# A change to a kernel

A Trainium2 kernel in raw Bass. Each change is traced through the code before it is run; then its result is given, and at the end why.

## The inputs

From the reference program:

~~~python
D_MODEL = 1024
BATCH = 1
SEQ = 128
DEPTH = 2
DEC_BATCH = 1
DEC_SEQ = 512
PAST_LEN = 128
GRID_W = 64
HEAD_DIM = 64
MIX_WIDTH = D_MODEL
GROUP_WIDTH = MIX_WIDTH // 4
N_HEADS_A = GROUP_WIDTH // HEAD_DIM
KV_HEADS_A = 2
Q_PER_KV = N_HEADS_A // KV_HEADS_A
N_HEADS_C = GROUP_WIDTH // HEAD_DIM
N_FOURIER_GROUPS = GROUP_WIDTH // HEAD_DIM
FOURIER_GROUP_DIM = HEAD_DIM
SHORT_CONV = 3
DELTA_CHUNK = 64
Q_BLOCK = 128
ROPE_THETA = 10000.0
D_FF = 2816
N_MOD = 9
EPS = 1e-6
SPLIT_SIZES = (N_HEADS_A * HEAD_DIM, KV_HEADS_A * HEAD_DIM, KV_HEADS_A * HEAD_DIM,
               GROUP_WIDTH, GROUP_WIDTH, GROUP_WIDTH,
               GROUP_WIDTH, GROUP_WIDTH, GROUP_WIDTH, GROUP_WIDTH,
               N_HEADS_C, N_HEADS_C, N_HEADS_C, N_HEADS_C,
               GROUP_WIDTH)
PROJ_WIDTH = sum(SPLIT_SIZES)
kernel_name = 'hybrid_diffusion_parallel_groups_step'
~~~

The reference program's inputs, by name, type and shape:

~~~text
x_prompt: float32 [1, 128, 1024]
x_sample: float32 [1, 512, 1024]
c: float32 [1, 1024]
cache_k: float32 [1, 2, 2, 128, 64]
cache_v: float32 [1, 2, 2, 128, 64]
state_delta: float32 [1, 2, 2, 4, 64, 64]
c_ctx: float32 [1024]
mod_w: float32 [2, 1024, 9216]
mod_b: float32 [2, 9216]
norm_ffn1: float32 [2, 1024]
norm_mix: float32 [2, 1024]
norm_ffn2: float32 [2, 1024]
ffn1_w1: float32 [2, 1024, 2816]
ffn1_w3: float32 [2, 1024, 2816]
ffn1_w2: float32 [2, 2816, 1024]
ffn2_w1: float32 [2, 1024, 2816]
ffn2_w3: float32 [2, 1024, 2816]
ffn2_w2: float32 [2, 2816, 1024]
w_in: float32 [2, 1024, 2576]
w_out: float32 [2, 1024, 1024]
q_norm: float32 [2, 64]
k_norm: float32 [2, 64]
conv_b_w: float32 [2, 3, 256]
conv_c_w: float32 [2, 3, 768]
delta_a_log: float32 [2, 2, 4]
delta_dt_bias: float32 [2, 2, 4]
delta_norm: float32 [2, 64]
final_norm: float32 [1024]
~~~

## The kernel

This version passes the check below. Parts that the changes do not touch are left out, as marked.

~~~python
from contextlib import ExitStack
import concourse.bass as bass
from concourse import mybir
F32 = mybir.dt.float32
F32R = mybir.dt.float32r
ALU = mybir.AluOpType
ACT = mybir.ActivationFunctionType
AX = mybir.AxisListType
P = 128
D = 1024
KC = D // P
DEPTH = 2
CTX, LAT = 128, 512
T = CTX + LAT
NT = T // P
FF = 2816
HEAD = 64
# ... lines 18 to 21 left out
BLK = 256
# ... lines 23 to 31 left out
C_QA, C_KA, C_VA, C_GB, C_GC, C_XB, C_QC, C_KC, C_VC, C_ZC, C_XD = 0, 2, 3, 4, 6, 8, 10, 12, 14, 16, 18
# ... lines 33 to 43 left out
T_TRI = T_NEG + 256
T_SUM = T_TRI + 256
T_BC = T_SUM + 98
T_ROT = T_BC + 7 * 128
T_IDC = T_ROT + 128
T_ALL = T_IDC + CELL
U_COS, U_SIN, U_DFT, U_CL, U_SL, U_CC, U_SCX = 0, 512, 1024, 1280, 1280 + 2048, 1280 + 4096, 1280 + 4096 + 128
# ... lines 51 to 64 left out
    def __init__(self, sem, per_layer, credit=0):
        self.sem, self.per_layer, self.credit = sem, per_layer, credit
    def at(self, layer, n):
        return layer * self.per_layer + (n + self.credit)
def build(nc, a, tables, mixer_tables, outs):
    with ExitStack() as ctx:
        ps_all = ctx.enter_context(nc.psum_tensor("ps", [P, 4096], F32))
        place = [((int(nc.sbuf_base) + 63) // 64) * 64]
        made = {}
        def at(name, cols, dt=F32, offset=None):
            off = place[0] if offset is None else offset
            t = nc.alloc_sbuf_tensor_at(name, [P, cols], dt, offset=off)
            if offset is None:
                place[0] = off + (cols * 4 + 31) // 32 * 32
            made[name] = off
            return t
        xT = at("xT", KC * T)[:].rearrange("p (c t) -> p c t", c=KC)
        hh = at("hh", KC * T, F32R)[:].rearrange("p (c t) -> p c t", c=KC)
        hl = at("hl", KC * T, F32R)[:].rearrange("p (c t) -> p c t", c=KC)
# ... lines 84 to 87 left out
        PT = PTt[:].rearrange("p (c t) -> p c t", c=21)
# ... lines 89 to 91 left out
        PS = PT[:, 20, :]
        tb = at("tb", T_ALL)[:]
# ... lines 94 to 101 left out
        ast = at("ast", 16)[:]
        gsm = at("gsm", 400)[:]
        adt = at("adt", 4)[:]
# ... lines 105 to 112 left out
        rrow = cv
        xcs = at("xcs", 5 * 256, F32, made["hh"] + 4 * T * 4)[:].rearrange("p (t n) -> p t n", t=5)
        kall = ar("kall", A0 + 1280, T)
        vtok = ar("vtok", A0 + 1920, 6 * 128).rearrange("p (t n) -> p t n", t=6)
        pexp = [ar(f"pexp{b}", (A0 + 2688, U_CL)[b], 2 * T).rearrange("p (g t) -> p g t", g=2) for b in range(2)]
        pTs = [ar(f"pTs{g}", (A0 + 3968, U_CL + 2 * T)[g], T).rearrange("p (k n) -> p k n", k=5) for g in range(2)]
# ... lines 119 to 142 left out
        def half(b):
            return slice(CELL * b, CELL * b + CELL)
        def delta_tiles(i):
            return (slice(0, P), slice(0, P)) if i == 0 else (slice(i * P, (i + 1) * P), slice((NT - i) * P, (NT - i + 1) * P))
        oC = PT[:, 0:2, :]
# ... lines 148 to 154 stand in the diff
        rt = PT[:, 10, :]
        ssum = PT[:, 20, :]
        t1 = PT[:, 8:10, :]
        mraw = [PTt[:, 12 * T + 2048 * m:12 * T + 2048 * (m + 1)].rearrange("p (k n) -> p k n", k=KC) for m in range(2)]
        mrow = PTt[:, 12 * T + 4096:12 * T + 5120].rearrange("p (m n) -> p m n", m=2)
# ... lines 160 to 166 stand in the diff
        mask = lambda d, lv: tcol(T_MASK + (d * LEVELS + lv) * CELL, CELL)
        idc = tcol(T_IDC, CELL)
        negm = lambda d: tcol(T_NEG + 128 * d)
        tri = lambda d: tcol(T_TRI + 128 * d)
        def bank(b, n=512, at=0):
            return ps_all[:, b * 512 + at:b * 512 + at + n]
        def pair(q):
            return ps_all[:, q * 1024 + 192:q * 1024 + 832]
        def cells(b, at, n=1):
# ... lines 176 to 179 left out
        def tiles5(b):
            return ps_all[:, b * 512 + 384:b * 512 + 1024].rearrange("p (t n) -> p t n", t=5)
# ... lines 182 to 185 left out
        def ev(name, per_layer, credit=0):
            return Event(S(name), per_layer, credit)
# ... lines 188 to 194 left out
        tables_in, masks_in, out_done, st_in = S("tables_in"), S("masks_in"), S("out_done"), S("st_in")
# ... lines 196 to 207 left out
        mt_in, dft_in, ft_in = ev("mt_in", 16 * 5), ev("dft_in", 16), ev("ft_in", 16)
        cv_ready, cv_used = ev("cv_ready", 6), ev("cv_used", 6)
        ob_ready, ob_hi = ev("ob_ready", 1), ev("ob_hi", 1)
        sq7_ready, nr_done, nq_ready, nrow_ready = (ev(n, 2) for n in ("sq7_ready", "nr_done", "nq_ready", "nrow_ready"))
        bc_done, bc_used = ev("bc_done", 9), ev("bc_used", 9)
        tr_done, tr_used, rot_done, roped = ev("tr_done", 1), ev("tr_used", 1), ev("rot_done", 3), ev("roped", 1)
        nmax_ready, p_exp, p_ready, pT_done, pT_used = (ev(n, 20) for n in ("nmax_ready", "p_exp", "p_ready", "pT_done", "pT_used"))
        s_done, pv_done, pv_used = ev("s_done", 10), ev("pv_done", 10), ev("pv_used", 10)
        f1_done, f1_used, f2_done, f_hi, f_lo = (ev(n, 2) for n in ("f1_done", "f1_used", "f2_done", "f_hi", "f_lo"))
# ... lines 217 to 223 stand in the diff
            ("y", LEVELS), ("ye", YE_TILE), ("p1", LEVELS - 1), ("kb", 1),
            ("wt", 2), ("wte", 2), ("vn", 1), ("vne", 1), ("os", 1), ("ose", 1))) for d in range(2)]
        st_out = ev("st_out", 16 * 4)
        oc_ready, oc_gate, oc_hi, oc_lo = ev("oc_ready", 1), ev("oc_gate", 1), ev("oc_hi", 1), ev("oc_lo", 1)
        kv_out = ev("kv_out", 32)
# ... lines 229 to 242 left out
        def settle(eng):
            eng.sem_inc(settled, 1)
        def raw_count(l, s, use, extra=0):
# ... lines 246 to 251 left out
        def _(sp):
            sp.dma_start(tb[:, 0:T_HEAD], tables[:, 0:T_HEAD]).then_inc(tables_in, 16)
# ... lines 254 to 281 left out
            for l in range(DEPTH):
# ... lines 283 to 299 left out
                for j in range(4):
# ... lines 301 to 303 left out
                    cols = wout[:, j * BLK:(j + 1) * BLK]
# ... lines 305 to 326 left out
        def _(pool):
# ... lines 328 to 342 left out
            def vectors(l):
# ... lines 344 to 350 left out
                for v, name in ((V_QN, "q_norm"), (V_KN, "k_norm"), (V_DN, "delta_norm")):
                    for g in range(2):
                        pool.dma_start(lrow[l][v:v + 1, g * HEAD:(g + 1) * HEAD], a[name][l:l + 1]).then_inc(vec_in[l], 16)
# ... lines 354 to 369 left out
            for l in range(DEPTH):
# ... lines 371 to 374 left out
                settle(pool)
                for lo, hi, there in ((U_DFT, U_CL, dft_in), (U_CL, U_ALL, ft_in), (0, U_DFT, mt_in)):
                    pool.dma_start(ub[:, lo:hi], mixer_tables[:, lo:hi]).then_inc(there.sem, 16)
# ... lines 378 to 383 stand in the diff
                pool.dma_start(vtok[:, 0, :].rearrange("p (h n) -> p h n", h=2),
                               a["cache_v"][0, one].rearrange("o h t n -> (o t) h n")).then_inc(mt_in.sem, 16)
                pool.wait_ge(tr_used.sem, tr_used.at(l, 1))
                settle(pool)
                pool.dma_start(outs[2][0, one].rearrange("o h t n -> (o t) h n"),
                               kct.rearrange("p (h n) -> p h n", h=2)).then_inc(kv_out.sem, 16)
                pool.dma_start(outs[3][0, one].rearrange("o h t n -> (o t) h n"),
                               vtok[:, 5, :].rearrange("p (h n) -> p h n", h=2)).then_inc(kv_out.sem, 16)
# ... lines 392 to 399 left out
                pool.drain().then_inc(oz_ready.sem, 1)
                pool.wait_ge(oz_ready.sem, oz_ready.at(l, 1))
                settle(pool)
                for c in range(2):
                    for g in range(2):
                        pool.dma_start(Slat[64 * g:64 * g + 64, :, c, 64 * g:64 * g + 64],
                                       a["state_delta"][0, one, :, 2 * c + g].rearrange("o d k v -> (o k) d v")).then_inc(st_in, 16)
# ... lines 407 to 429 left out
        def _(pe):
            def fp32(out, lhsT, rhs, start=True, stop=True, loose=False):
                return pe.matmul(out, lhsT, rhs, start=start, stop=stop, skip_group_check=loose)
# ... lines 433 to 560 left out
            for l in range(DEPTH):
# ... lines 562 to 585 left out
                def head_norm_rows(k, chunks):
                    pe.wait_ge(sq7_ready.sem, sq7_ready.at(l, k + 1))
                    for lo, hi in HALVES:
                        for c in range(chunks):
                            mm = fp32(pair(0)[0:14, lo:hi], tb[:, T_SUM + 14 * c:T_SUM + 14 * c + 14],
                                      (sq7 if k == 0 else PT[:, 4:6, :])[:, c, lo:hi], c == 0, c == chunks - 1)
                    mm.then_inc(nr_done.sem, 1)
                def head_norm_spread(k, chunks):
                    pe.wait_ge(nrow_ready.sem, nrow_ready.at(l, k + 1))
                    for c in range(chunks):
                        n = 7 * k + c
                        if c >= 2:
                            pe.wait_ge(bc_used.sem, bc_used.at(l, n - 1))
                        for lo, hi in HALVES:
                            mm = fp32(pair(c % 2)[:, lo:hi], tb[0:14, T_BC + 128 * c:T_BC + 128 * c + 128],
                                      rrow[0:14, 0, lo:hi] if k == 0 else PT[0:14, 8, lo:hi])
                        mm.then_inc(bc_done.sem, 1)
                def fourier_features(c):
                    if c:
                        pe.wait_ge(f_lo.sem, f_lo.at(l, c))
                    for t in range(NT):
                        mm = fp32(ps_all[:, 2816 + t * 256:2816 + (t + 1) * 256], PT[:, C_XD + c, t * P:(t + 1) * P], ub[:, U_DFT:U_DFT + 256])
                    mm.then_inc(f1_done.sem, 1)
                def fourier_tokens(c):
                    pe.wait_ge(f1_used.sem, f1_used.at(l, c + 1))
                    fp32(bank(4, 128, 384), xcs[:, 0, 0:128], ub[:, U_CC:U_CC + 128], True, False)
                    fp32(bank(4, 128, 384), xcs[:, 0, 128:256], ub[:, U_SCX:U_SCX + 128], False, True)
                    for t in range(1, NT):
                        for g in range(2):
                            u0 = (U_CL, U_SL)[g] + (t - 1) * 512
                            mm = fp32(bank(5), xcs[:, t, g * 128:(g + 1) * 128], ub[:, u0:u0 + 512], t == 1 and g == 0, t == NT - 1 and g == 1)
                    mm.then_inc(f2_done.sem, 1)
                pe.wait_ge(masks_in, 16)
                pe.wait_ge(proj_done.sem, proj_done.at(l, 1))
                if l + 1 < DEPTH:
                    pe.wait_ge(vec_in[l + 1], 16 * 12)
# ... lines 622 to 633 stand in the diff
                    pe.transpose(bank(0, 128, (t - 1) * 128), PT[:, C_VA, t * P:(t + 1) * P], ident)
                pe.transpose(bank(1, 128, 0), PT[:, C_VA, 0:P], ident)
# ... lines 636 to 643 stand in the diff
                    n, c = j // 2, j % 2
                    if j:
                        pe.wait_ge(p_exp.sem, p_exp.at(l, 2 * j))
                    for lo, hi in HALVES if n else ((0, P),):
                        for g in range(2):
                            r = half(g)
                            mm = fp32(pair(g)[:, lo:hi], PT[r, C_QA + c, n * P:(n + 1) * P],
                                      kall[r, lo:hi] if n else PT[r, C_KA, lo:hi])
# ... lines 652 to 658 stand in the diff
                    mm.then_inc(pT_done.sem, 1)
                def values(j):
                    keys = range(5) if j >= 2 else (0,)
# ... lines 662 to 704 stand in the diff
                    for h, g in QUADS:
                        r = half(g)
                        mm = fp32(cell(b, at, h, r), lhsT[r, h, :], rhs(r, h))
                    return mm
                def broadcasts(i, d):
                    e, cols, z = dv[d], delta_tiles(i)[d], next_bank(i, d)
                    if i and d == 1:
                        pe.wait_ge(dv[0]["lt"].sem, dv[0]["lt"].at(l, i + 1))
                    elif i:
# ... lines 714 to 725 stand in the diff
                    pe.wait_ge(e["diff"].sem, e["diff"].at(l, i + 1))
                    pe.wait_ge(e["staged"].sem, e["staged"].at(l, i + 1))
                    for h in range(4):
                        g, c = 64 * (h % 2), h // 2
                        kT = PT[g:g + 64, C_KC + c, cols]
                        fp32(bank(z + h % 2, P, c * P), kT, PT[g:g + 64, C_QC + c, cols])
                        mm = fp32(bank(z + h % 2, P, 256 + c * P), kT, b["kbT"][g:g + 64, c, :])
                    mm.then_inc(e["gram"].sem, 1)
# ... lines 734 to 800 left out
                def state_out(i):
                    St = Slat if i else Sctx
                    for d in range(2):
# ... lines 804 to 810 left out
                                     False, True, loose=True)
# ... lines 812 to 822 stand in the diff
                        first_turn(i + 1)
# ... lines 824 to 870 left out
        def _(act):
# ... lines 872 to 884 left out
            def norm(l, st):
                for c in range(KC):
                    act.wait_ge(t1_ready.sem, t1_ready.at(l, 8 * st + c + 1))
                    for s, lo, hi in STREAMS:
                        mm = act.activation(hh[:, c, lo:hi], t1[:, c % 2, lo:hi], ACT.Identity,
                                            bias=mods[l][:, 24 * st + c, s:s + 1])
# ... lines 891 to 895 left out
            def feed_forward(l, f, ahead=None):
# ... lines 897 to 905 left out
                def chunk(i, c, more, q=0, mod=False):
# ... lines 907 to 968 left out
            for l in range(DEPTH):
# ... lines 970 to 987 left out
                act.copy(PS[0:64, :], pair(2)[0:64, :]).then_inc(acc_used.sem, 1)
                act.drain().then_inc(acc_used.sem, 1)
                act.drain().then_inc(proj_done.sem, 1)
                def fourier_features(c):
                    act.wait_ge(f1_done.sem, f1_done.at(l, c + 1))
                    if c:
                        act.wait_ge(f2_done.sem, f2_done.at(l, c))
                    act.copy(xcs, ps_all[:, 2816:4096].rearrange("p (t n) -> p t n", t=5)).then_inc(f1_used.sem, 1)
                def fourier_tokens(c):
                    act.wait_ge(f2_done.sem, f2_done.at(l, c + 1))
                    act.copy(hh[:, 6 + c, :].rearrange("p (t n) -> p t n", t=5), tiles5(4)).then_inc(f_hi.sem, 1)
                for n in range(3):
                    act.activation(sq7[:, n, :], PT[:, NORMS[n], :], ACT.Square)
                for n in range(6):
# ... lines 1002 to 1006 left out
                    if n == 0:
# ... lines 1008 to 1028 stand in the diff
                        act.wait_ge(nmax_ready.sem, nmax_ready.at(l, 2 * j + g + 1))
                        a4 = 4 * (2 * (j % 2) + g)
                        act.activation(pexp[j % 2][:, g, 0:w], pair(g)[:, 0:w], ACT.Exp, bias=ast[:, a4 + 1:a4 + 2],
                                       scale=HEAD ** -0.5, accum_out=ast[:, a4 + 2:a4 + 3]).then_inc(p_exp.sem, 1)
                def turned(j):
# ... lines 1034 to 1036 left out
                    for g in range(2):
                        act.wait_ge(pT_done.sem, pT_done.at(l, 2 * j + g + 1))
                        act.copy(pTs[g][:, 0:w, :], tiles5(4 + 2 * g)[:, 0:w, :]).then_inc(pT_used.sem, 1)
                exps(0)
                for j in range(10):
# ... lines 1042 to 1065 stand in the diff
                    act.activation(b["E"], b["E"], ACT.Exp).then_inc(e["decay"].sem, 1)
                def levels(i):
                    for lv in range(1, LEVELS):
                        for d in range(2):
                            b, e = dd[d], dv[d]
                            act.wait_ge(e["y"].sem, e["y"].at(l, LEVELS * i + lv))
                            act.copy(b["Y"].rearrange("p (k g) t -> p k (g t)", k=2), cells(inverse_bank(d), 0)[:, 0]).then_inc(e["ye"].sem, 1)
# ... lines 1073 to 1077 left out
                def cross(i):
                    for d in range(2):
                        b, e = dd[d], dv[d]
                        act.wait_ge(e["y"].sem, e["y"].at(l, LEVELS * i + LEVELS))
                        act.copy(b["W"][half(1 - d)], hc(bank(out_bank(d), 256, 256)[half(1 - d), :])).then_inc(e["ye"].sem, 1)
                def corner(i):
                    for d in range(2):
                        b, e = dd[d], dv[d]
                        act.wait_ge(e["wt"].sem, e["wt"].at(l, 2 * i + 1))
                        act.mul(b["TF"][half(d), :, half(1 - d)], hc(bank(out_bank(d), 256)[half(d), :]), -1.0).then_inc(e["wte"].sem, 1)
# ... lines 1088 to 1092 left out
                def new_values(i):
                    for d in range(2):
# ... lines 1095 to 1102 stand in the diff
                corner(NT - 1)
                keys_in(NT - 1)
# ... lines 1105 to 1109 left out
                act.activation(PT[0:14, 9, :], pair(0)[0:14, :], ACT.Sqrt, bias=tb[0:14, T_SC + 1:T_SC + 2],
                               scale=1.0 / HEAD).then_inc(nq_ready.sem, 1)
                act.wait_ge(oc_gate.sem, oc_gate.at(l, 1))
                act.copy(hh[:, 4:6, :], oC).then_inc(oc_hi.sem, 1)
# ... lines 1114 to 1126 left out
        def _(ve):
# ... lines 1128 to 1266 left out
            for l in range(DEPTH):
# ... lines 1268 to 1291 left out
                def fourier_lo(c):
                    ve.wait_ge(f_hi.sem, f_hi.at(l, c + 1))
                    ve.tensor_tensor(hl[:, 6 + c, :].rearrange("p (t n) -> p t n", t=5), tiles5(4),
                                     hh[:, 6 + c, :].rearrange("p (t n) -> p t n", t=5).bitcast(F32), ALU.subtract).then_inc(f_lo.sem, 1)
                for n in range(6):
                    if n >= 2:
                        ve.wait_ge(cv_used.sem, cv_used.at(l, n - 1))
# ... lines 1299 to 1313 stand in the diff
                        v = V_QN if n < 2 else V_KN
                        i = ve.scalar_tensor_tensor(PT[:, c, :], PT[:, c, :], vcol[:, v:v + 1], pair(n % 2), ALU.mult, ALU.mult)
# ... lines 1316 to 1324 stand in the diff
                    ve.tensor_tensor(rtmp, bank((2, 3, 6)[n]), ub[:, U_SIN:U_SIN + 512], ALU.mult)
                    ve.tensor_tensor(PT[:, c, CTX:T], PT[:, c, CTX:T], ub[:, U_COS:U_COS + 512], ALU.mult)
                    ve.drain()
                    i = ve.tensor_tensor(kall[:, CTX:T] if c == C_KA else PT[:, c, CTX:T], PT[:, c, CTX:T], rtmp, ALU.add)
                    ve.drain()
                ve.drain().then_inc(roped.sem, 1)
                def peaks(j):
                    w = T if j >= 2 else P
                    ve.wait_ge(s_done.sem, s_done.at(l, j + 1))
                    for g in range(2):
                        a4 = 4 * (2 * (j % 2) + g)
# ... lines 1336 to 1386 stand in the diff
                cg = lambda x: x.rearrange("p (c g) t -> p c g t", c=2)
                def tile(i, d):
                    return 0 if i == 0 else (i, NT - i)[d]
                def col(k, i, d, h, p0=0, p1=P):
                    at = 40 * k + 8 * tile(i, d) + 4 * d + h
                    return gsm[p0:p1, at:at + 1]
                def staging(i, d):
                    b, e, cols = dd[d], dv[d], delta_tiles(i)[d]
# ... lines 1395 to 1400 left out
                    ve.tensor_tensor(b["qg"][i % 3], bb[:, 0], PT[:, C_QC:C_QC + 2, cols], ALU.mult).then_inc(e["staged"].sem, 1)
                def products(i, d):
                    b, e = dd[d], dv[d]
                    ve.wait_ge(e["decay"].sem, e["decay"].at(l, i + 1))
# ... lines 1405 to 1412 left out
                    ve.tensor_tensor(cg(b["X"][i % 2])[r], gram[r, 1, :, :, o], cg(b["E"])[r, :, :, o], ALU.mult).then_inc(e["lt"].sem, 1)
# ... lines 1414 to 1429 left out
                def levels(i):
                    for lv in range(1, LEVELS):
                        for d in range(2):
# ... lines 1433 to 1438 left out
                            else:
                                ve.tensor_tensor(hx(b["W"][half(d)]), hx(b["TJ"][half(d), 0]), cells(z, 128)[half(d), 0], ALU.subtract).then_inc(e["tt"].sem, 1)
# ... lines 1441 to 1450 left out
                def state_step(i):
                    St = Slat if i else Sctx
                    for d in range(2):
                        e, cols = dv[d], delta_tiles(i)[d]
                        ve.wait_ge(e["os"].sem, e["os"].at(l, i + 1))
                        ve.tensor_tensor(oC[:, :, cols], oC[:, :, cols], bank(out_bank(d), 256).rearrange("p (c t) -> p c t", c=2), ALU.add)
                        for c in range(2):
                            for g in range(2):
                                r = slice(64 * g, 64 * g + 64)
                                sv = St[r, d, c, r]
                                w = ve.scalar_tensor_tensor(sv, sv, col(G_EGL, i, d, 2 * c + g, 64 * g, 64 * g + 64),
                                                            bank(out_bank(d), 64, 256 + 128 * c + 64 * g)[r, :],
                                                            ALU.mult, ALU.add)
# ... lines 1464 to 1466 left out
                    staging(0, d)
# ... lines 1468 to 1473 stand in the diff
                        ve.drain()
# ... lines 1475 to 1479 left out
                ve.wait_ge(nq_ready.sem, nq_ready.at(l, 2))
                ve.reciprocal(PT[0:14, 8, :], PT[0:14, 9, :]).then_inc(nrow_ready.sem, 1)
                for c in range(2):
                    ve.wait_ge(bc_done.sem, bc_done.at(l, 8 + c))
                    ve.scalar_tensor_tensor(oC[:, c, :], oC[:, c, :], vcol[:, V_DN:V_DN + 1], pair(c % 2), ALU.mult, ALU.mult).then_inc(bc_used.sem, 1)
                ve.drain()
                ve.tensor_tensor(oC, oC, PT[:, C_ZC:C_ZC + 2, :], ALU.mult).then_inc(oc_gate.sem, 1)
                ve.wait_ge(oc_hi.sem, oc_hi.at(l, 1))
                ve.tensor_tensor(hl[:, 4:6, :], oC, hh[:, 4:6, :].bitcast(F32), ALU.subtract).then_inc(oc_lo.sem, 1)
# ... lines 1489 to 1506 left out
            for t in range(NT):
                ve.wait_ge(fin_t, t + 1)
                ve.tensor_scalar(fin_row[:, t, 0:512], bank(fin_bank(t, 0)), tok_inv[:, t:t + 1], None, ALU.mult).then_inc(fin_e, 1)
def out_residual(ve, l, j, residual, unit_done):
    s, use = (2, 0, 1, 2)[j], (3, 4, 4, 4)[j]
# ... lines 1512 to 1515 left out
def _tables():
    import numpy as np
    p = np.arange(P)
    tb = np.zeros((P, T_ALL))
# ... lines 1520 to 1530 left out
    tb[:, T_NEG + P:T_NEG + 2 * P] = np.where(i <= j, 0, -1e30)
    tb[:, T_TRI:T_TRI + P] = j <= i
    tb[:, T_TRI + P:T_TRI + 2 * P] = j >= i
    for c in range(7):
        for g in range(2):
# ... lines 1536 to 1541 stand in the diff
        for s in range(2):
            tb[32 * g + s, T_SEL + s] = 1
    q = HEAD // 4
# ... lines 1545 to 1595 left out
~~~

## The check

Each version is built for the chip and then run in the instruction-level simulator with its race detector on. The run must end, and the outputs must be finite and agree with the reference within bounds. A version can fail by a data race, a semaphore race, a deadlock, NaN or inf, wrong values, a read of memory that it has not written, or a refusal by the build. The simulator fills memory that was never written with NaN and refuses most reads of bytes that still belong to an earlier tile. The race detector takes semaphore waits and drains, with what follows from them, as order. Queue order serves between TensorE's matmuls and transposes, except in the row-tile case below; on another engine it does not order a compute instruction's write after an earlier compute instruction's read, whatever the distance. It also counts as data races, when nothing orders them, two engines on one PSUM bank and 32-partition quadrant, reads included; two matmuls from different row tiles of one tiling mode into one bank and quadrant; and two Pool instructions in which different Q7 cores both read or both write the same 16 partitions, the cores being counted from each operand's start partition. A wait on an engine's compute instruction covers its earlier compute instructions. Most reads of SBUF or PSUM bytes last written under another tensor's name are refused, padding included.

## Change 1, to the kernel above

~~~diff
--- before.py
+++ after.py
@@ -148,7 +148,9 @@
         ktok = PT[:, 4:6, :].rearrange("p c (t n) -> p c t n", t=NT)
         vtokc = PT[:, 6:8, :].rearrange("p c (t n) -> p c t n", t=NT)
         gcr = PT[0:8, 8, :]
-        er = PT[0:8, 9, :]
+        er = PT[64:72, 9, :]
+        br = PT[64:72, 20, :]
+        sg = PT[0:8, 9, :]
         Sctx = PT[:, 2, 0:512].rearrange("p (d c n) -> p d c n", d=2, c=2)
         Slat = PT[:, 3, 0:512].rearrange("p (d c n) -> p d c n", d=2, c=2)
         sqr = PT[:, 10:12, :]
@@ -160,7 +162,7 @@
         sil = PT[:, 8:10, :]
         gf = PT[:, 10:12, :]
         gk = lambda i: gsm[:, 40 * i:40 * i + 40].rearrange("p (t e) -> p t e", t=NT)
-        G_BETA, G_G, G_GC, G_EG, G_BG, G_KD, G_EGL, G_T = range(8)
+        G_BETA, G_G, G_GC, G_EG, G_BG, G_KD, G_EGL, G_T, G_ALL = range(9)
         def tcol(c, n=128):
             return tb[:, c:c + n]
         ident, ones = tcol(T_ID), tcol(T_ONE)
@@ -217,7 +219,7 @@
         e_rows, rows_ready, e_ln = ev("e_rows", 1), ev("rows_ready", 1), ev("e_ln", 1)
         sp_x = ev("sp_x", 1)
         gt_done, gt_used, gc_done, gc_ready, gexp_ready, gcol_ready = (ev(n, 1) for n in ("gt_done", "gt_used", "gc_done", "gc_ready", "gexp_ready", "gcol_ready"))
-        gr_done, gr_used, kv_done, kv_used = ev("gr_done", 1), ev("gr_used", 1), ev("kv_done", 4), ev("kv_used", 4)
+        gr_done, gr_used, kv_done, kv_used = ev("gr_done", 2), ev("gr_used", 2), ev("kv_done", 4), ev("kv_used", 4)
         oz_ready = ev("oz_ready", 1)
         dv = [dict((n, ev(f"{n}{d}", k * NT)) for n, k in (
             ("bcast", 1), ("diff", 1), ("decay", 1), ("staged", 1), ("gram", 1), ("lt", 1), ("bm", LEVELS), ("b1", 1), ("tt", TT_TILE),
@@ -378,6 +380,7 @@
                 for g, name in enumerate(("delta_a_log", "delta_dt_bias")):
                     pool.dma_start(adt[32:40, g:g + 1], a[name][one].rearrange("o d (h u) -> (o d h) u", u=1)).then_inc(mt_in.sem, 16)
                 pool.wait_ge(bc_used.sem, bc_used.at(l, 7))
+                pool.wait_ge(mt_in.sem, mt_in.at(l, 48))
                 settle(pool)
                 pool.dma_start(ckr.rearrange("p (h n) -> p h n", h=2),
                                a["cache_k"][0, one].rearrange("o h t n -> (o t) h n")).then_inc(mt_in.sem, 16)
@@ -622,12 +625,11 @@
                     pe.transpose(bank(2, 128), lrow[l + 1], ident).then_inc(vecT_done, 1)
                 pe.wait_ge(dft_in.sem, dft_in.at(l, 16))
                 fourier_features(0)
+                head_norm_rows(0, 7)
                 pe.wait_ge(ft_in.sem, ft_in.at(l, 16))
                 fourier_tokens(0)
-                head_norm_rows(0, 7)
+                head_norm_spread(0, 7)
                 fourier_features(1)
-                head_norm_spread(0, 7)
-                fourier_tokens(1)
                 pe.wait_ge(bc_used.sem, bc_used.at(l, 7))
                 pe.wait_ge(mt_in.sem, mt_in.at(l, 80))
                 for t in range(1, NT):
@@ -636,8 +638,16 @@
                 pe.transpose(bank(1, 128, 128), PT[:, C_KA, 0:P], ident)
                 pe.transpose(bank(1, 128, 256), ckr, ident).then_inc(tr_done.sem, 1)
                 for n, c in enumerate((C_QA, C_QA + 1, C_KA)):
+                    if n == 2:
+                        pe.wait_ge(f1_used.sem, f1_used.at(l, 2))
                     fp32(bank((2, 3, 6)[n]), tcol(T_ROT), PT[:, c, CTX:T]).then_inc(rot_done.sem, 1)
-                pe.wait_ge(f_lo.sem, f_lo.at(l, 2))
+                pe.wait_ge(rows_ready.sem, rows_ready.at(l, 1))
+                for t in range(NT):
+                    pe.transpose(bank(1, 8, 384 + 8 * t), PS[0:8, t * P:(t + 1) * P], ident[0:8, 0:8])
+                for t in range(NT):
+                    mm = pe.transpose(bank(7, 8, 8 * t), PS[32:40, t * P:(t + 1) * P], ident[32:40, 32:40])
+                mm.then_inc(gt_done.sem, 1)
+                fourier_tokens(1)
                 pe.wait_ge(roped.sem, roped.at(l, 1))
                 pe.wait_ge(tr_used.sem, tr_used.at(l, 1))
                 def scores(j):
@@ -652,7 +662,7 @@
                     mm.then_inc(s_done.sem, 1)
                 def turn(j, g):
                     pe.wait_ge(p_ready.sem, p_ready.at(l, 2 * j + g + 1))
-                    if j and g == 0:
+                    if j and g == 1:
                         pe.wait_ge(pv_used.sem, pv_used.at(l, j))
                     for t in range(5 if j >= 2 else 1):
                         mm = pe.transpose(tiles5(4 + 2 * g)[:, t, :], pexp[j % 2][:, g, t * P:(t + 1) * P], ident)
@@ -662,43 +672,45 @@
                     pe.wait_ge(pT_used.sem, pT_used.at(l, 2 * j + 2))
                     for t in keys:
                         for g in range(2):
-                            mm = fp32(bank(4, P)[half(g), :], vtok[:, t if j >= 2 else 5, half(g)], pTs[g][:, t, :], t == 0, t == keys[-1])
+                            mm = fp32(bank(6, P)[half(g), :], vtok[:, t if j >= 2 else 5, half(g)], pTs[g][:, t, :], t == 0, t == keys[-1])
                     mm.then_inc(pv_done.sem, 1)
-                scores(0)
-                for j in range(10):
-                    turn(j, 0)
-                    if j < 9:
-                        scores(j + 1)
-                    turn(j, 1)
-                    values(j)
-                pe.wait_ge(pv_used.sem, pv_used.at(l, 10))
-                for k, (chunk) in enumerate((C_KC, C_KC + 1, C_VC, C_VC + 1)):
+                def gate_sums():
+                    pe.wait_ge(gt_used.sem, gt_used.at(l, 1))
+                    for d in range(2):
+                        fp32(bank(4, 40).rearrange("p (t d h) -> p t d h", t=NT, d=2)[:, :, d, :], tri(d), gk(G_G)[:, :, 4 * d:4 * d + 4])
+                    fp32(bank(4, 40, 40), ones, gk(G_G)).then_inc(gc_done.sem, 1)
+                def beta_rows():
+                    pe.wait_ge(p_exp.sem, p_exp.at(l, 20))
+                    for t in range(NT):
+                        mm = fp32(tiles5(0)[64:72, t, :], gk(G_BETA)[:, t, :], ident)
+                    mm.then_inc(gr_done.sem, 1)
+                def decay_rows():
+                    for t in range(NT):
+                        pe.transpose(tiles5(2)[0:8, t, :], gk(G_GC)[:, t, :], ident)
+                        mm = fp32(tiles5(2)[64:72, t, :], gk(G_GC)[:, t, :], ident)
+                    mm.then_inc(gr_done.sem, 1)
+                def key_turns(k):
                     if k >= 2:
                         pe.wait_ge(kv_used.sem, kv_used.at(l, k - 1))
                     for t in range(NT):
-                        mm = pe.transpose(tiles5((4, 6)[k % 2])[:, t, :], PT[:, chunk, t * P:(t + 1) * P], ident)
+                        mm = pe.transpose(tiles5((4, 6)[k % 2])[:, t, :], PT[:, (C_KC, C_KC + 1, C_VC, C_VC + 1)[k], t * P:(t + 1) * P], ident)
                     mm.then_inc(kv_done.sem, 1)
-                pe.wait_ge(rows_ready.sem, rows_ready.at(l, 1))
+                scores(0)
                 pe.wait_ge(f_lo.sem, f_lo.at(l, 2))
-                settle(pe)
-                for t in range(NT):
-                    pe.transpose(bank(0, 8, 8 * t), PS[0:8, t * P:(t + 1) * P], ident[0:8, 0:8])
-                for t in range(NT):
-                    mm = pe.transpose(bank(2, 8, 8 * t), PS[32:40, t * P:(t + 1) * P], ident[32:40, 32:40])
-                mm.then_inc(gt_done.sem, 1)
-                pe.wait_ge(gt_used.sem, gt_used.at(l, 1))
-                for d in range(2):
-                    fp32(bank(1, 40).rearrange("p (t d h) -> p t d h", t=NT, d=2)[:, :, d, :], tri(d), gk(G_G)[:, :, 4 * d:4 * d + 4])
-                fp32(bank(1, 40, 40), ones, gk(G_G)).then_inc(gc_done.sem, 1)
-                pe.wait_ge(gc_ready.sem, gc_ready.at(l, 1))
-                for t in range(NT):
-                    mm = pe.transpose(tiles5(2)[0:8, t, :], gk(G_GC)[:, t, :], ident)
-                mm.then_inc(gr_done.sem, 1)
-                pe.wait_ge(gr_used.sem, gr_used.at(l, 1))
-                pe.wait_ge(gcol_ready.sem, gcol_ready.at(l, 1))
-                pe.wait_ge(kv_used.sem, kv_used.at(l, 4))
-                pe.wait_ge(oz_ready.sem, oz_ready.at(l, 1))
-                pe.wait_ge(st_in, 48 + 64 * (l + 1))
+                for j in range(10):
+                    if j < 9:
+                        scores(j + 1)
+                    else:
+                        pe.wait_ge(gc_ready.sem, gc_ready.at(l, 1))
+                        beta_rows()
+                    turn(j, 0)
+                    if j == 9:
+                        decay_rows()
+                    turn(j, 1)
+                    values(j)
+                    if j == 1:
+                        gate_sums()
+                pe.wait_ge(gr_used.sem, gr_used.at(l, 2))
                 settle(pe)
                 h2 = lambda b: bank(b, 256).rearrange("p (c t) -> p c t", c=2)
                 def in_cells(b, at, lhsT, rhs):
@@ -714,12 +726,10 @@
                         for o in range(2):
                             pe.wait_ge(dv[o]["tt"].sem, dv[o]["tt"].at(l, TT_TILE * (i - 1) + 1))
                     for h in range(4):
-                        r = 4 * d + h
+                        r, c = 4 * d + h, h // 2
+                        sel = tb[64:72, T_BC + 128 * (2 * d + c):T_BC + 128 * (2 * d + c) + 128]
                         fp32(bank(z, P, P * h), ident[0:8, r:r + 1].to_broadcast([8, P]), gcr[:, cols])
-                    for c in range(2):
-                        sel = tb[0:8, T_BC + 128 * (2 * d + c):T_BC + 128 * (2 * d + c) + 128]
-                        fp32(bank(z + 1, 128, 128 * c), sel, er[:, cols])
-                        mm = fp32(bank(z + 1, 128, 256 + 128 * c), sel, PS[0:8, cols])
+                        mm = fp32(bank(z + 1, 128, 256 * (h % 2) + 128 * c), sel, (er, br)[h % 2][:, cols])
                     mm.then_inc(e["bcast"].sem, 1)
                 def grams(i, d):
                     b, e, cols, z = dd[d], dv[d], delta_tiles(i)[d], next_bank(i, d)
@@ -812,11 +822,19 @@
                         for c in range(2):
                             mm = fp32(bank(out_bank(d), 128, 256 + 128 * c), b["kdec"][:, c, :], b["vnew"][:, c, :])
                         mm.then_inc(e["os"].sem, 1)
-                for d in range(2):
-                    broadcasts(0, d)
-                for d in range(2):
-                    grams(0, d)
+                broadcasts(0, 0)
+                pe.wait_ge(pv_used.sem, pv_used.at(l, 10))
+                key_turns(0)
+                broadcasts(0, 1)
+                key_turns(1)
+                grams(0, 0)
+                key_turns(2)
+                grams(0, 1)
+                key_turns(3)
                 first_turn(0)
+                pe.wait_ge(kv_used.sem, kv_used.at(l, 4))
+                pe.wait_ge(oz_ready.sem, oz_ready.at(l, 1))
+                pe.wait_ge(st_in, 48 + 64 * (l + 1))
                 for i in range(NT):
                     levels(i)
                     if i + 1 < NT:
@@ -1008,21 +1026,30 @@
                         fourier_features(0)
                     if n == 3:
                         sq.then_inc(sq7_ready.sem, 1)
-                        fourier_tokens(0)
                 act.activation(PT[:, C_ZC:C_ZC + 2, :], PT[:, C_ZC:C_ZC + 2, :], ACT.Silu)
                 act.drain()
                 act.wait_ge(nr_done.sem, nr_done.at(l, 1))
                 act.activation(rrow[0:14, 1, :], pair(0)[0:14, :], ACT.Sqrt, bias=tb[0:14, T_SC + 1:T_SC + 2],
                                scale=tb[0:14, T_SC:T_SC + 1]).then_inc(nq_ready.sem, 1)
-                fourier_features(1)
+                fourier_tokens(0)
                 act.wait_ge(ob_ready.sem, ob_ready.at(l, 1))
                 act.copy(hh[:, 2:4, :], PT[:, C_GB:C_GB + 2, :]).then_inc(ob_hi.sem, 1)
-                fourier_tokens(1)
+                act.wait_ge(mt_in.sem, mt_in.at(l, 48))
+                act.activation(sg, PS[0:8, :], ACT.Exp, scale=-1.0)
+                act.activation(adt[32:40, 2:3], adt[32:40, 0:1], ACT.Exp).then_inc(e_rows.sem, 1)
+                act.wait_ge(sp_x.sem, sp_x.at(l, 1))
+                act.activation(PT[32:40, 9, :], PS[32:40, :], ACT.Abs)
+                act.drain()
+                act.activation(PT[32:40, 9, :], PT[32:40, 9, :], ACT.Exp, scale=-1.0)
+                act.drain()
+                act.activation(PT[32:40, 9, :], PT[32:40, 9, :], ACT.Ln, bias=ones[32:40, 0:1]).then_inc(e_ln.sem, 1)
+                fourier_features(1)
                 act.wait_ge(tr_done.sem, tr_done.at(l, 1))
                 act.copy(vtok[:, 1:5, :], bank(0).rearrange("p (t n) -> p t n", t=4))
                 act.copy(vtok[:, 5, :], bank(1, 128))
                 act.copy(kct, bank(1, 128, 128))
                 act.copy(kall[:, 0:P], bank(1, 128, 256)).then_inc(tr_used.sem, 1)
+                fourier_tokens(1)
                 def exps(j):
                     w = T if j >= 2 else P
                     for g in range(2):
@@ -1042,24 +1069,17 @@
                     turned(j)
                     if j < 9:
                         exps(j + 1)
-                act.activation(er, PS[0:8, :], ACT.Exp, scale=-1.0)
-                act.activation(adt[32:40, 2:3], adt[32:40, 0:1], ACT.Exp).then_inc(e_rows.sem, 1)
-                act.wait_ge(sp_x.sem, sp_x.at(l, 1))
-                act.activation(PT[32:40, 9, :], PS[32:40, :], ACT.Abs)
-                act.drain()
-                act.activation(PT[32:40, 9, :], PT[32:40, 9, :], ACT.Exp, scale=-1.0)
-                act.drain()
-                act.activation(PT[32:40, 9, :], PT[32:40, 9, :], ACT.Ln, bias=ones[32:40, 0:1]).then_inc(e_ln.sem, 1)
-                for k in range(4):
+                    if j == 3:
+                        act.wait_ge(gc_ready.sem, gc_ready.at(l, 1))
+                        act.activation(gk(G_EG), gk(G_GC), ACT.Exp)
+                        act.activation(gk(G_KD), gk(G_T), ACT.Exp)
+                        act.activation(gk(G_EGL), gk(G_ALL), ACT.Exp).then_inc(gexp_ready.sem, 1)
+                act.wait_ge(gr_done.sem, gr_done.at(l, 2))
+                act.copy(gcr.rearrange("p (t n) -> p t n", t=5), tiles5(2)[0:8])
+                act.activation(er.rearrange("p (t n) -> p t n", t=5), tiles5(2)[64:72], ACT.Exp).then_inc(gr_used.sem, 1)
+                def key_tiles(k):
                     act.wait_ge(kv_done.sem, kv_done.at(l, k + 1))
                     act.copy((ktok, vtokc)[k // 2][:, k % 2], tiles5((4, 6)[k % 2])).then_inc(kv_used.sem, 1)
-                act.wait_ge(gc_ready.sem, gc_ready.at(l, 1))
-                act.activation(gk(G_EG), gk(G_GC), ACT.Exp)
-                act.activation(gk(G_KD), gk(G_T), ACT.Exp)
-                act.activation(gk(G_EGL), bank(1, 40, 40).rearrange("p (t e) -> p t e", t=NT), ACT.Exp).then_inc(gexp_ready.sem, 1)
-                act.wait_ge(gr_done.sem, gr_done.at(l, 1))
-                act.copy(gcr.rearrange("p (t n) -> p t n", t=5), tiles5(2)[0:8])
-                act.activation(er.rearrange("p (t n) -> p t n", t=5), tiles5(2)[0:8], ACT.Exp).then_inc(gr_used.sem, 1)
                 def decay(i, d):
                     b, e = dd[d], dv[d]
                     act.wait_ge(e["diff"].sem, e["diff"].at(l, i + 1))
@@ -1095,8 +1115,12 @@
                         b, e = dd[d], dv[d]
                         act.wait_ge(e["vn"].sem, e["vn"].at(l, i + 1))
                         act.copy(b["vnew"], bank(out_bank(d), 256, 256).rearrange("p (c t) -> p c t", c=2)).then_inc(e["vne"].sem, 1)
-                for d in range(2):
-                    decay(0, d)
+                key_tiles(0)
+                decay(0, 0)
+                key_tiles(1)
+                decay(0, 1)
+                key_tiles(2)
+                key_tiles(3)
                 for i in range(NT):
                     levels(i)
                     cross(i)
@@ -1299,15 +1323,15 @@
                     conv(cv[:, n % 2, :], PT[:, C_QC + n, :], lambda j, n=n: V_CONVC + 6 * j + n).then_inc(cv_ready.sem, 1)
                 for c in range(2):
                     if c:
-                        fourier_lo(0)
+                        ve.wait_ge(nq_ready.sem, nq_ready.at(l, 1))
+                        ve.reciprocal(rrow[0:14, 0, :], rrow[0:14, 1, :]).then_inc(nrow_ready.sem, 1)
                     ve.tensor_tensor(PT[:, C_XB + c, :], PT[:, C_XB + c, :], PT[:, C_GC + c, :], ALU.mult)
                     ve.drain()
                     conv(PT[:, C_GC + c, :], PT[:, C_XB + c, :], lambda j, c=c: V_CONVB + 2 * j + c)
                     ve.drain()
                     i = ve.tensor_tensor(PT[:, C_GB + c, :], PT[:, C_GB + c, :], PT[:, C_GC + c, :], ALU.mult)
                 i.then_inc(ob_ready.sem, 1)
-                ve.wait_ge(nq_ready.sem, nq_ready.at(l, 1))
-                ve.reciprocal(rrow[0:14, 0, :], rrow[0:14, 1, :]).then_inc(nrow_ready.sem, 1)
+                fourier_lo(0)
                 for n, c in enumerate(NORMS):
                     ve.wait_ge(bc_done.sem, bc_done.at(l, n + 1))
                     if n < 3:
@@ -1316,9 +1340,19 @@
                     else:
                         i = ve.tensor_tensor(PT[:, c, :], PT[:, c, :], pair(n % 2), ALU.mult)
                     i.then_inc(bc_used.sem, 1)
+                    if n == 1:
+                        ve.wait_ge(mt_in.sem, mt_in.at(l, 48))
+                        ve.tensor_scalar(PS[32:40, :], PS[32:40, :], adt[32:40, 1:2], None, ALU.add).then_inc(sp_x.sem, 1)
+                    if n == 3:
+                        ve.wait_ge(e_rows.sem, e_rows.at(l, 1))
+                        ve.tensor_scalar(PS[0:8, :], sg, 1.0, None, ALU.add)
+                    if n == 5:
+                        ve.wait_ge(e_ln.sem, e_ln.at(l, 1))
+                        ve.scalar_tensor_tensor(PS[32:40, :], PS[32:40, :], 0.0, PT[32:40, 9, :], ALU.max, ALU.add)
+                        ve.drain()
+                        ve.tensor_scalar(PS[32:40, :], PS[32:40, :], adt[32:40, 2:3], -1.0, ALU.mult, ALU.mult).then_inc(rows_ready.sem, 1)
                 ve.wait_ge(ob_hi.sem, ob_hi.at(l, 1))
                 ve.tensor_tensor(hl[:, 2:4, :], PT[:, C_GB:C_GB + 2, :], hh[:, 2:4, :].bitcast(F32), ALU.subtract)
-                fourier_lo(1)
                 ve.wait_ge(mt_in.sem, mt_in.at(l, 80))
                 for n, c in enumerate((C_QA, C_QA + 1, C_KA)):
                     ve.wait_ge(rot_done.sem, rot_done.at(l, n + 1))
@@ -1336,51 +1370,48 @@
                         ve.tensor_reduce(ast[:, a4:a4 + 1], pair(g)[:, 0:w], AX.X, ALU.max)
                         ve.drain()
                         ve.tensor_scalar(ast[:, a4 + 1:a4 + 2], ast[:, a4:a4 + 1], -HEAD ** -0.5, None, ALU.mult).then_inc(nmax_ready.sem, 1)
-                def scales(j):
+                def scale(j, g):
                     w = T if j >= 2 else P
-                    for g in range(2):
-                        a4 = 4 * (2 * (j % 2) + g)
-                        ve.wait_ge(p_exp.sem, p_exp.at(l, 2 * j + g + 1))
-                        ve.reciprocal(ast[:, a4 + 3:a4 + 4], ast[:, a4 + 2:a4 + 3])
-                        ve.drain()
-                        ve.tensor_scalar(pexp[j % 2][:, g, 0:w], pexp[j % 2][:, g, 0:w], ast[:, a4 + 3:a4 + 4], None, ALU.mult).then_inc(p_ready.sem, 1)
+                    a4 = 4 * (2 * (j % 2) + g)
+                    ve.wait_ge(p_exp.sem, p_exp.at(l, 2 * j + g + 1))
+                    ve.reciprocal(ast[:, a4 + 3:a4 + 4], ast[:, a4 + 2:a4 + 3])
+                    ve.drain()
+                    ve.tensor_scalar(pexp[j % 2][:, g, 0:w], pexp[j % 2][:, g, 0:w], ast[:, a4 + 3:a4 + 4], None, ALU.mult).then_inc(p_ready.sem, 1)
                 def heads_out(j):
                     n, c = j // 2, j % 2
                     ve.wait_ge(pv_done.sem, pv_done.at(l, j + 1))
                     hs = hh[:, c, n * P:(n + 1) * P]
-                    ve.tensor_copy(hs, bank(4, P))
+                    ve.tensor_copy(hs, bank(6, P))
                     ve.drain()
-                    ve.tensor_tensor(hl[:, c, n * P:(n + 1) * P], bank(4, P), hs.bitcast(F32), ALU.subtract).then_inc(pv_used.sem, 1)
+                    ve.tensor_tensor(hl[:, c, n * P:(n + 1) * P], bank(6, P), hs.bitcast(F32), ALU.subtract).then_inc(pv_used.sem, 1)
+                def gate_columns():
+                    ve.wait_ge(gc_done.sem, gc_done.at(l, 1))
+                    ve.tensor_copy(gsm[:, 40 * G_ALL:40 * G_ALL + 40], bank(4, 40, 40))
+                    ve.tensor_copy(gk(G_GC), bank(4, 40).rearrange("p (t e) -> p t e", t=NT))
+                    ve.drain()
+                    ve.tensor_tensor(gk(G_T), gk(G_ALL), gk(G_GC), ALU.subtract)
+                    ve.drain()
+                    ve.tensor_scalar(gk(G_T), gk(G_T), 0.0, None, ALU.min).then_inc(gc_ready.sem, 1)
                 peaks(0)
+                fourier_lo(1)
+                ve.wait_ge(gt_done.sem, gt_done.at(l, 1))
+                ve.reciprocal(gsm[:, 0:40], bank(1, 40, 384))
+                ve.tensor_copy(gsm[:, 40:80], bank(7, 40)).then_inc(gt_used.sem, 1)
                 for j in range(10):
-                    scales(j)
+                    scale(j, 0)
+                    if j:
+                        heads_out(j - 1)
+                    scale(j, 1)
                     if j < 9:
                         peaks(j + 1)
-                    heads_out(j)
-                ve.tensor_scalar(PS[32:40, :], PS[32:40, :], adt[32:40, 1:2], None, ALU.add).then_inc(sp_x.sem, 1)
-                ve.wait_ge(e_rows.sem, e_rows.at(l, 1))
-                ve.tensor_scalar(PS[0:8, :], er, 1.0, None, ALU.add)
-                ve.wait_ge(e_ln.sem, e_ln.at(l, 1))
-                ve.scalar_tensor_tensor(PS[32:40, :], PS[32:40, :], 0.0, PT[32:40, 9, :], ALU.max, ALU.add)
-                ve.drain()
-                ve.tensor_scalar(PS[32:40, :], PS[32:40, :], adt[32:40, 2:3], -1.0, ALU.mult, ALU.mult).then_inc(rows_ready.sem, 1)
-                ve.wait_ge(gt_done.sem, gt_done.at(l, 1))
-                ve.reciprocal(gsm[:, 0:40], bank(0, 40))
-                ve.tensor_copy(gsm[:, 40:80], bank(2, 40)).then_inc(gt_used.sem, 1)
-                ve.wait_ge(gc_done.sem, gc_done.at(l, 1))
-                ve.tensor_copy(gk(G_GC), bank(1, 40).rearrange("p (t e) -> p t e", t=NT))
-                ve.drain()
-                ve.tensor_tensor(gk(G_T), bank(1, 40, 40).rearrange("p (t e) -> p t e", t=NT), gk(G_GC), ALU.subtract)
-                ve.drain()
-                ve.tensor_scalar(gk(G_T), gk(G_T), 0.0, None, ALU.min).then_inc(gc_ready.sem, 1)
-                ve.wait_ge(gexp_ready.sem, gexp_ready.at(l, 1))
-                ve.tensor_tensor(gk(G_BG), gk(G_BETA), gk(G_EG), ALU.mult)
-                ve.reciprocal(PS[0:8, :], PS[0:8, :])
-                ve.drain().then_inc(gcol_ready.sem, 1)
-                ve.wait_ge(kv_used.sem, kv_used.at(l, 4))
-                ve.wait_ge(gr_used.sem, gr_used.at(l, 1))
-                ve.wait_ge(oz_ready.sem, oz_ready.at(l, 1))
-                ve.wait_ge(st_in, 48 + 64 * (l + 1))
+                    if j == 1:
+                        gate_columns()
+                    if j == 4:
+                        ve.wait_ge(gexp_ready.sem, gexp_ready.at(l, 1))
+                        ve.tensor_tensor(gk(G_BG), gk(G_BETA), gk(G_EG), ALU.mult)
+                ve.wait_ge(gr_done.sem, gr_done.at(l, 1))
+                ve.tensor_copy(br.rearrange("p (t n) -> p t n", t=5), tiles5(0)[64:72]).then_inc(gr_used.sem, 1)
+                heads_out(9)
                 settle(ve)
                 id4 = idc.rearrange("p (o n) -> p o n", o=1).to_broadcast([P, 4, CELL])
                 hx = lambda x: x.rearrange("p (k g) t -> p k (g t)", k=2)
@@ -1468,6 +1499,9 @@
                 for d in range(2):
                     products(0, d)
                 first_inverse(0)
+                ve.wait_ge(kv_used.sem, kv_used.at(l, 4))
+                ve.wait_ge(oz_ready.sem, oz_ready.at(l, 1))
+                ve.wait_ge(st_in, 48 + 64 * (l + 1))
                 for i in range(NT):
                     levels(i)
                     if i + 1 < NT:
@@ -1536,6 +1570,8 @@
             r = 2 * c + g
             tb[64 * g:64 * g + 64, T_SUM + 14 * c + r] = 1
             tb[r, T_BC + 128 * c + 64 * g:T_BC + 128 * c + 64 * g + 64] = HEAD ** -0.5 if c >= 5 else 1
+            if c < 4:
+                tb[HEAD + r, T_BC + 128 * c + 64 * g:T_BC + 128 * c + 64 * g + 64] = 1
             tb[r, T_SC] = 1.0 / HEAD if c < 3 else 1
     tb[:, T_SC + 1] = EPS
     for g in range(4):
~~~

### Trace

1. The diff, hunk by hunk.
 - `er` moves to PT[64:72, 9]; new `br` = PT[64:72, 20] and `sg` = PT[0:8, 9].
 - `G_ALL` = 8 is new: gsm columns 320 to 359 of 400.
 - `gr_done` and `gr_used` go from 1 to 2 per layer.
 - Pool: new wait mt_in 48.
 - PE: head-norm and Fourier order changes. The gate transposes move up to bank 1 (columns 384..423) and bank 7, before `fourier_tokens(1)`.
 - PE attention: values move from bank 4 to bank 6, the pv_used wait moves to g == 1, and gate_sums (bank 4), beta_rows (tiles5(0)), decay_rows (tiles5(2)) and key_turns are spread out.
 - `broadcasts` reads `sel` at rows 64:72. The start of the delta phase is interleaved with the key turns.
 - ACT: gate activations move before `fourier_features(1)`, and `fourier_tokens(1)` goes after the `tr_used` copies. Exps of the gates sit at j == 3, followed by the gcr/er copies and key_tiles.
 - DVE: the reciprocal of nrow, fourier_lo, gate row steps, `scale`, `gate_columns` and the `br` copy move.
 - Tables: rows 64 + r of T_BC are filled for c < 4.

2. Bank arithmetic. `bank(b)` is bank b. `pair(q)` covers q*1024+192 to +832, so banks 2q and 2q+1. `tiles5(b)` covers 384..1023 from bank b, so its first tile is in bank b and four are in b+1. The Fourier feature output 2816..4095 covers banks 5, 6 and 7.

3. Does the head-norm and Fourier reorder deadlock? PE: features(0), rows(0), tokens(0), spread(0), features(1). Spread needs `nrow_ready`, which DVE now sends at c == 1 after `nq_ready`; ACT sends that after nr_done, before its tokens(0). From chunk 2 spread needs bc_used, which DVE sends after `ob_ready` and `fourier_lo(0)`; that needs f_hi 1, from ACT's tokens(0), whose f2_done PE sent before spread. ACT then waits ob_ready, sent before fourier_lo(0). It closes without a cycle.

4. Gate rows. ACT waits mt_in 48 (three DMAs of 16), then reads PS[0:8] into `sg`, PT[0:8, 9]. Chunk 9 is C_XB + 1, last used by DVE before `ob_ready`, which ACT has waited. DVE at n == 1 adds the bias and sends sp_x; at n == 3 it waits e_rows before it writes PS[0:8]; at n == 5 it waits e_ln, drains, and sends rows_ready. ACT sends e_rows before waiting sp_x, and PE keeps supplying bc_done. No cycle. The later mt_in DMAs wait bc_used 7 on Pool, and the new mt_in 48 wait separates them from the earlier three, so 48 cannot be met by other increments.

5. The moved gate transposes on PE. In order: `pe.wait_ge(bc_used.sem, bc_used.at(l, 7))`, transposes of C_VA to bank 0 and bank 1 columns 0..127, C_KA to bank 1 columns 128..255, and `ckr` to bank 1 columns 256..383 with tr_done. Then three rotations into banks 2, 3 and 6, the last after f1_used 2. Then `pe.wait_ge(rows_ready.sem, ...)` and `pe.transpose(bank(1, 8, 384 + 8 * t), PS[0:8, ...])` five times. Each has 128 output partitions, so all four quadrants of bank 1 are written.

6. Who else is on bank 1 then? ACT, after `act.wait_ge(tr_done.sem, ...)`, runs `act.copy(vtok[:, 1:5, :], bank(0)...)`, `act.copy(vtok[:, 5, :], bank(1, 128))`, `act.copy(kct, bank(1, 128, 128))` and `act.copy(kall[:, 0:P], bank(1, 128, 256)).then_inc(tr_used.sem, 1)`. Three of these read bank 1 on all partitions. Is there an order to the PE writes?
 - PE's `tr_used` wait stands after `fourier_tokens(1)` and after `roped`, so later than the new writes.
 - rows_ready comes from DVE at n == 5. Its ACT dependency is e_ln, which ACT issues before `fourier_features(1)` and so before the copies. It says nothing about them.
 - DVE's n == 6 follows rows_ready, and PE already waited bc_used 7, so rows_ready is met before the value transposes are even issued. The wait never stalls PE.
 - f1_used 2 comes from ACT's `fourier_features(1)`, the block just in front of the copies. It shows that the copies have not been covered; rather, they are about to start.
 - mt_in 80 was waited before the transposes and counts input DMAs only.
 No path leads from tr_used to the gate transposes.

7. Timing for layer 0. After f1_used 2, ACT copies bank 0 (512 columns) and then three 128-column pieces of bank 1. PE issues one 512-column rotation, then writes bank 1. The overlap is plausible as well as unordered. The columns are disjoint (0..383 against 384..423), but the Trainium skill's page "PSUM — Partial Sum Buffer" states that any two engines on one bank and quadrant collide, whether or not they touch the same bytes. The question of step 6 is therefore a fault.

8. Bank 7 for the PS[32:40] transposes: last read by ACT's Fourier copy, covered by f1_used 2. The two row tiles (rows 0 and 32) go to banks 1 and 7, so they do not share one. Closed.

9. Values in bank 6. turn(j, 1) writes banks 6 and 7. For j = 1 it waits pv_used 1, sent by heads_out(0), which DVE runs between scale(1, 0) and scale(1, 1); PE turn(1, 0) needs only the first. values(j) waits pT_used 2j+2, after ACT read tiles5(6). Last trip: heads_out(9) follows the `br` copy, and key_turns(0) waits pv_used 10. Closed.

10. gate_sums after values(1) writes bank 4 columns 0..79; pT_used 4 covers ACT's reads there. gate_columns reads bank 4 at DVE j == 1. turn(2, 0) writes bank 4 only after p_ready 5, from scale(2, 0), later on DVE than gate_columns. Closed.

11. DVE's reciprocal of bank(1, 40, 384) follows gt_done. scores(0) and scores(1) use only banks 0 and 2 (192..319 and 1216..1343). scores(2) reaches bank 1 after p_exp 4, which needs peaks(1), later on DVE than the reciprocal. Closed.

12. beta_rows waits p_exp 20, so tiles5(0) and tiles5(2) are free. decay_rows writes partitions 0:8 and 64:72, in different quadrants. `br` is written by DVE with gr_used and `er` by ACT, and PE waits gr_used 2. Two engines increment gr_used once each and only the full 2 is waited. gr_done 1 can be met only by beta_rows, since PE increments in order. In `broadcasts`, row tile 0 writes bank z and row 64 writes bank z + 1, so no bank is shared; the table rows 64 + r exist for c < 4, r < 8. Closed.

13. Weighing. Steps 3, 4 and 8 to 12 close. Step 6 stands: PE writes bank 1 with only waits that precede ACT's three reads of it, on every layer, before attention starts. No value would change, because the columns are disjoint, but the check counts a shared bank and quadrant as a data race. The forecast is a PSUM bank conflict between the gate transposes and the `vtok`, `kct` and `kall` copies.

Verdict before the run: it fails with a data race (chance of passing: 5 in 100).

### Result

The version failed with a data race.

~~~text
PsumBankConflict: PSUM bank conflict (core 0): Activation READ(ps) and the earlier PE WRITE(ps) both use PSUM bank 1, partitions 0-31, and nothing orders them: the earlier instruction is PE instruction #4650 and engine Activation is only synchronized with PE instructions through #4642.
Prior Instruction I-3216 :  PE Matmult out=[dt.float32@ps_set+928:[[4096, 128], [1, 8]]] in=[dt.float32@tb_70_set:[[2738, 8], [1, 8]], dt.float32@PT_67_set+13312:[[13440, 8], [1, 128]]] start_tensor_calc=True stop_tensor_calc=True is_transpose=True tile_size=(32, 128) tile_position=(0, 0) 
Current Instruction I-12554 : ACT TensorCopy out=[dt.float32@vtok_90_set+640:[[768, 128], [1, 128]]] in=[dt.float32@ps_set+512:[[4096, 128], [1, 128]]] 
~~~

## Trying a fix

Step 6 of the trace found it, and step 7 weighed it. I-3216 is the PE gate transpose of `PS[0:8, 0:P]` into bank 1, column 416 + 512 = `ps` offset 928 less 32, t = 4; I-12554 is ACT's `vtok[:, 5, :]` copy at offset 512. ACT knows PE only through #4642, not #4650.

~~~diff
--- before.py
+++ after.py
@@ -643,4 +643,5 @@
                     fp32(bank((2, 3, 6)[n]), tcol(T_ROT), PT[:, c, CTX:T]).then_inc(rot_done.sem, 1)
                 pe.wait_ge(rows_ready.sem, rows_ready.at(l, 1))
+                pe.wait_ge(tr_used.sem, tr_used.at(l, 1))
                 for t in range(NT):
                     pe.transpose(bank(1, 8, 384 + 8 * t), PS[0:8, t * P:(t + 1) * P], ident[0:8, 0:8])
@@ -650,5 +651,4 @@
                 fourier_tokens(1)
                 pe.wait_ge(roped.sem, roped.at(l, 1))
-                pe.wait_ge(tr_used.sem, tr_used.at(l, 1))
                 def scores(j):
                     n, c = j // 2, j % 2
~~~

`tr_used` stands on ACT's last bank 1 copy, so the earlier wait orders all three reads before the gate transposes, and still guards `scores(0)`. No cycle arises: ACT's copies need only `f1_done` 2 and `tr_done`, both sent by PE before, and ACT's `fourier_tokens(1)` follows the copies. No count changes. The remaining risk is a second conflict hidden behind this one, likely in the interleaved start of the delta phase, where `next_bank` and `first_turn` are left out. Chance of passing: 87 in 100.

The patched version passed the check.

The run confirms that the order from ACT's copies to the gate transposes was missing, and shows no second fault in the interleaved delta start; the patched version was not run on a chip. The patch cures the fault. It gives up the overlap of PE's `fourier_tokens(1)` with those copies. The cause misnames the write: 928 is 512 + 416, with nothing to subtract, and t = 4 reads `PS[0:8, 512:640]`, not "`PS[0:8, 0:P]`". The copies also need more than `f1_done` 2 and `tr_done`: earlier in ACT's queue stand waits such as `sp_x` 1 and, in `fourier_features(1)`, `f2_done` 1. PE's wait for `rows_ready` shows that ACT is past `sp_x`, and PE sends `f2_done` 1 in `fourier_tokens(0)`, so there is still no cycle.

## Why change 1 failed

In the kernel before the change, the gate transposes used banks 0 and 2 and stood after attention, behind the same `tr_used` wait. The deciding rule, in the stated check and the Trainium skill's page "PSUM — Partial Sum Buffer", is that two engines may not use one bank and quadrant unordered, even at disjoint columns. By that page an overlap on a chip raises `PSUM_COLLISION` and mostly gives the reader wrong data (not run).

The trace in hindsight. The forecast of the trace was right, and step 6 decided it.

Step 13 is false in "No value would change, because the columns are disjoint". The PSUM page reports that colliding readers mostly get wrong data even at disjoint columns of a bank, so `vtok`, `kct` or `kall` could be damaged on a chip (not run).

The bank arithmetic recounts correctly: gate columns 384..423 against 0..383 for the copies. The patched version keeps the protocols of steps 3, 4 and 8 to 12, with the gate transposes still ahead of `fourier_tokens(1)`, and its pass supports their closings in the simulator.

To carry over. When PE work is hoisted into spare columns of a PSUM bank, check that every other engine's access to that bank and quadrant, read or write and at any column, is ordered before or after the PE writes; waits for the inputs of the PE work need not give that order.
